# A change to a kernel

A Trainium2 kernel in raw Bass. Each change is traced through the code before it is run; then its result is given, and at the end why.

## The inputs

From the reference program:

~~~python
D_MODEL = 1024
BATCH = 1
SEQ = 512
DEPTH = 2
GLA_HEADS = 4
GLA_DK = 64
GLA_DV = 128
GLA_GATE_RANK = 16
GLA_TAU = 16.0
GLA_CHUNK = 64
MLSTM_HEADS = 4
MLSTM_DH = 128
MLSTM_CONV = 4
MLSTM_CHUNK = 64
SB_HEADS = 8
SB_DH = 64
SB_BLOCK = 128
DIL_PAIRS = ((128, 1), (512, 4), (2048, 16))
DIL_HEADS_PER_GROUP = 4
DIL_DH = 64
DIL_HEADS = len(DIL_PAIRS) * DIL_HEADS_PER_GROUP
N_REL_BUCKETS = 32
REL_MAX_DIST = 2048
D_FF = ((8 * D_MODEL + 3 * 256 - 1) // (3 * 256)) * 256
LN_EPS = 1e-5
RES_ALPHA = (2 * DEPTH) ** 0.25
OUT_BETA = (8 * DEPTH) ** -0.25
ADA_SCALE = 0.1
NEG_INF = -1e30
N_EVEN = (DEPTH + 1) // 2
N_ODD = DEPTH // 2
GLA_QK = GLA_HEADS * GLA_DK
GLA_V = GLA_HEADS * GLA_DV
ML_W = MLSTM_HEADS * MLSTM_DH
AB_SPLITS = (GLA_QK, GLA_QK, GLA_V, GLA_V, GLA_GATE_RANK, 2 * ML_W, ML_W, MLSTM_HEADS, MLSTM_HEADS, ML_W)
AB_IN = sum(AB_SPLITS)
AB_OUT = GLA_V + ML_W
SB_W = SB_HEADS * SB_DH
DIL_W = DIL_HEADS * DIL_DH
CD_IN = sum(CD_SPLITS)
def setup_inputs(seed: int = 0) -> dict:
    key = jax.random.key(seed)
    ks = jax.random.split(key, 22)
    nrm = lambda k, shape, s: jax.random.normal(k, shape, jnp.float32) * s
    d = D_MODEL
    return {
        'x': nrm(ks[0], (BATCH, SEQ, d), 1.0),
        'c': nrm(ks[1], (BATCH, d), 1.0),
        'ada_w': nrm(ks[2], (DEPTH, d, 6 * d), ADA_SCALE * d ** -0.5),
        'ada_b': nrm(ks[3], (DEPTH, 6 * d), 0.01),
        'ln_g': 1.0 + nrm(ks[4], (DEPTH, 2, d), 0.02),
        'ln_b': nrm(ks[5], (DEPTH, 2, d), 0.02),
        'ab_w_in': nrm(ks[6], (N_EVEN, d, AB_IN), d ** -0.5),
        'gla_wa_up': nrm(ks[7], (N_EVEN, GLA_GATE_RANK, GLA_QK), GLA_GATE_RANK ** -0.5),
        'gla_ba': nrm(ks[8], (N_EVEN, GLA_QK), 0.1),
        'gla_norm_g': 1.0 + nrm(ks[9], (N_EVEN, GLA_V), 0.02),
        'ml_conv_w': nrm(ks[10], (N_EVEN, MLSTM_CONV, 2 * ML_W), MLSTM_CONV ** -0.5),
        'ml_conv_b': nrm(ks[11], (N_EVEN, 2 * ML_W), 0.01),
        'ml_b_i': nrm(ks[12], (N_EVEN, MLSTM_HEADS), 0.1),
        'ml_b_f': jnp.linspace(3.0, 6.0, MLSTM_HEADS)[None, :] + nrm(ks[13], (N_EVEN, MLSTM_HEADS), 0.1),
        'ml_norm_g': 1.0 + nrm(ks[14], (N_EVEN, ML_W), 0.02),
        'ab_w_out': nrm(ks[15], (N_EVEN, AB_OUT, d), OUT_BETA * AB_OUT ** -0.5),
        'cd_w_in': nrm(ks[16], (N_ODD, d, CD_IN), d ** -0.5),
        'rel_bias': nrm(ks[17], (N_REL_BUCKETS, DIL_HEADS), 0.5),
        'cd_w_out': nrm(ks[18], (N_ODD, CD_OUT, d), OUT_BETA * CD_OUT ** -0.5),
        'ffn_w1': nrm(ks[19], (DEPTH, d, D_FF), d ** -0.5),
        'ffn_w3': nrm(ks[20], (DEPTH, d, D_FF), d ** -0.5),
        'ffn_w2': nrm(ks[21], (DEPTH, D_FF, d), OUT_BETA * D_FF ** -0.5),
    }
def setup_inputs(seed=0):
    import zlib
    import numpy as np
    out = dict(_drawn_inputs(seed))
    spreads = {}
    factors = {'ada_b': 4.543,
     'gla_wa_up': 3.403,
     'gla_ba': 8.0,
     'gla_norm_g': 141.75,
     'ml_conv_b': 8.0,
     'ml_b_i': 200.0,
     'ml_norm_g': 155.636,
     'rel_bias': 4.95}
    for name, (base, spread) in spreads.items():
        noise = np.random.default_rng([zlib.crc32(name.encode()), seed]).standard_normal(out[name].shape)
        drawn = base * np.exp(spread * noise) if base else spread * noise
        out[name] = jnp.asarray(drawn.astype(out[name].dtype))
    for name, factor in factors.items():
        out[name] = (out[name] * factor).astype(out[name].dtype)
    return out
~~~

## The kernel

This version passes the check below. Parts that the changes do not touch are left out, as marked.

~~~python
from contextlib import ExitStack
import numpy as np
import concourse.bass as bass
from concourse import mybir
ALU = mybir.AluOpType
ACT = mybir.ActivationFunctionType
F32 = mybir.dt.float32
F32R = mybir.dt.float32r
U32 = mybir.dt.uint32
P = 128
D = 1024
S = 512
KC = D // P
TB = S // P
# ... lines 15 to 18 left out
ALPHA = 4 ** 0.25
# ... lines 20 to 22 left out
SLOT = 1024
RAW = 4
RING = 4
# ... lines 26 to 76 left out
SLOTS, N_USED = slot_table()
# ... lines 78 to 94 left out
C_IDENT, C_ONE, C_ZERO, C_KEEP, C_DROP, C_TRI, C_ONES = 0, 128, 129, 130, 258, 386, 514
# ... lines 96 to 114 left out
V_C = 0
V_ADAB = V_C + KC
# ... lines 117 to 128 left out
def build_program(nc, wstream, astream, xT, vecs, const, const0, wa_up, dsel, rel, ln_rows, out):
    ctx = ExitStack()
    sems = {}
    def sem(name):
        if name not in sems:
            sems[name] = ctx.enter_context(nc.semaphore(name))
        return sems[name]
    place = [16512]
    def at(name, shape, dt=F32, offset=None):
        size = int(np.prod(shape[1:])) * 4
        size = (size + 31) // 32 * 32
        if offset is None:
# ... lines 141 to 147 stand in the diff
    raw = at("raw", [P, RAW, SLOT])
    w_hi = at("w_hi", [P, RING, SLOT], F32R)
    w_lo = at("w_lo", [P, RING, SLOT], F32R)
    ada_raw_at = place[0]
    ada_raw = at("ada_raw", [P, 2, SLOT])
    ada_acc = at("ada_acc", [P, SLOT])
    tmp = at("tmp", [P, 2, S])
    cst = at("cst", [P, C_N])
    vec = at("vec", [P, V_N])
    c_act = at("c_act", [P, KC])
    mod = at("mod", [P, 12, KC])
# ... lines 159 to 161 left out
    stats = at("stats", [P, 16, 6])
    mv = at("mv", [P, 16, 2])
    rstd = at("rstd", [P, 16])
# ... lines 165 to 168 left out
    nmr = at("nmr", [P, TB])
    warm = at("warm", [P, 1])
    arena = place[0]
    assert arena + 22528 * 4 <= 229344, arena
    def ar(name, shape, col, dt=F32):
        assert arena + (col + int(np.prod(shape[1:]))) * 4 <= 229344, (name, arena)
        return at(name, shape, dt, offset=arena + 4 * col)
    hid_hi = ar("hid_hi", [P, FC, S], 0, F32R)
    hid_lo = ar("hid_lo", [P, FC, S], FC * S, F32R)
    gate_mixer = ar("gate_mixer", [P, D], 8192)
    ln_rows2 = ar("ln_rows2", [P, 2, D], 9216)
# ... lines 180 to 186 stand in the diff
    vb = ar("vb", [P, TB, 4, 129], 6144)
    qk = ar("qk", [P, KC, S], 8208)
# ... lines 189 to 224 left out
    ps = ctx.enter_context(nc.psum_tensor("ps", [P, 8, S], F32))
    psf = ps[:].rearrange("p b n -> p (b n)")
    ident = cst[:, C_IDENT:C_IDENT + P]
    one_col = cst[:, C_ONE:C_ONE + 1]
# ... lines 229 to 250 left out
    def group(name, free0, free1):
        use(name, free0, last(name), own=2)
        use(name + "+", free1, last(name))
# ... lines 254 to 299 left out
    def tile_of(n, width=P):
        return slice(n * width, (n + 1) * width)
    eps_col = vec_eps[:]
    GLA_BANK = (4, 5, 6, 7)
    O_BANK = (4, 5, 6, 4)
# ... lines 305 to 317 left out
    def v_src(name, tb):
        part, b = (name, tb) if tb < 2 else (name + "+", tb - 2)
        bank = ps[:, pair(part) + b, :]
# ... lines 321 to 330 left out
        h, part = score_step(s)
# ... lines 332 to 340 left out
    def skew_rows(eng):
        eng.dma_start(bass.AP(skew.tensor, 0, [[P * SKEW, 12], [SKEW + 1, P], [1, F_LEN]]),
                      bass.AP(f_dram.tensor, 0, [[F_LEN, 12], [0, P], [1, F_LEN]])).then_inc(sem("skewed"), 16)
    def load_bias(eng):
        for col, g, n in ((0, 1, P), (P, 2, P), (2 * P, 0, 2 * P)):
            eng.dma_start(bt[:, :, col:col + n], skew.rearrange("(h g) q x -> g q h x", g=3)[g][:, :, P - 1:P - 1 + n]
# ... lines 347 to 352 stand in the diff
        return psf[:, 2 * S * tb:2 * S * (tb + 1)]
# ... lines 354 to 360 stand in the diff
        if name not in OUT_K:
# ... lines 362 to 364 left out
        return bass.AP(wstream.tensor, start, [[SLOT, P], [panel_size, 4], [1, 256]])
# ... lines 366 to 372 stand in the diff
        sp.dma_start(vec[:], vecs).then_inc(sem("in_vec"), 16)
        for q in range(4):
# ... lines 375 to 378 left out
            if q == 3:
                sp.dma_start(x_in[:, 0:4, :], xT[0:4 * P].rearrange("(k p) t -> p k t", p=P)).then_inc(sem("in_x0"), 16)
        sp.dma_start(raw[:, 0, :], wstream[0]).then_inc(sem("raw_landed0"), 16)
        sp.dma_start(x_in[:, 4:8, :], xT[4 * P:].rearrange("(k p) t -> p k t", p=P)).then_inc(sem("in_x1"), 16)
# ... lines 383 to 394 left out
        def gate_out(i):
            sp.wait_ge(sem("gate_ready"), i + 1)
            sp.dma_start(bass.AP(row_dram.tensor, (6 + i) * D, [[1, P], [P, KC]]), gate1[:, i, :],
# ... lines 398 to 404 stand in the diff
        def load_ada(i):
# ... lines 406 to 408 left out
        s0 = SLOTS["ffn0"][0]
        for s in range(RAW, s0):
            load(s)
            if s in ADA_AFTER:
                for k in range(KC):
                    load_ada(KC * ADA_AFTER[s] + k)
# ... lines 415 to 461 left out
        with sp.Fori(1, FC // 2) as j:
            for u in range(4):
                sp.wait_ge(sem("w_lo_ready"), 4 * j + (s1 + u - RAW + 1))
                sp.dma_start(raw[:, (s1 + u) % RAW, :], wstream[bass.ds(4 * j + (s1 + u + store_of("ffn1")), 1)].rearrange("s p n -> p (s n)")
                             ).then_inc(sem(f"raw_landed{(s1 + u) % RAW}"), 16)
        d1 = SLOTS["down1"][0]
        for i in range(FC):
# ... lines 469 to 471 left out
            if i == 8:
                sp.wait_ge(sem("slot_done"), d1)
                gate_in(3)
# ... lines 475 to 481 stand in the diff
        def split(s, slot):
# ... lines 483 to 485 left out
        assert RAW == RING
        with pool.Fori(0, N_USED // RING) as i:
            for u in range(RING):
                split(RING * i + u, u)
        for s in range(N_USED // RING * RING, N_USED):
            split(s, s % RING)
    @block.scalar
    def _(act):
        done = [0]
        def to_hi(s, slot, wait_free=True):
            act.wait_ge(sem(f"raw_landed{slot}"), 16 + 16 * (s // RAW) if isinstance(s, int) else 4 * s + (16 - 4 * slot))
            if wait_free:
                act.wait_ge(sem("slot_done"), s - RING + 1)
            nc.scalar.activation(w_hi[:, slot, :], raw[:, slot, :], ACT.Copy).then_inc(sem("w_hi_ready"), 1)
        def hi_until(n):
            for s in range(done[0], min(n, N_USED)):
                to_hi(s, s % RING, s >= RING)
            done[0] = max(done[0], min(n, N_USED))
        def ahead(name):
            hi_until(SLOTS[name][0] + SLOTS[name][1] + RING - 1)
        def hi_of_chunk(e, n):
            act.wait_ge(sem("h_tmp_ready"), e + 1)
            nc.scalar.activation(h_hi[:, n, :], tmp[:, e % 2, :], ACT.Copy).then_inc(sem("h_hi_ready"), 1)
# ... lines 509 to 512 left out
        for n in range(KC):
            hi_of_chunk(H_BASE["in"] + n, n)
# ... lines 515 to 524 stand in the diff
                wait_full(act, part, 0)
# ... lines 526 to 533 stand in the diff
        nc.scalar.activation(rows[:, 1, :], rows[:, 1, :], ACT.Ln, bias=1.0).then_inc(sem("row_act"), 1)
        ahead("va")
# ... lines 536 to 540 left out
        for p in range(2):
            act.wait_ge(step, p + 1)
            nc.scalar.activation(t1[:, p, :], t1[:, p, :], ACT.Ln, bias=1.0).then_inc(step, 1)
        for p in range(2):
            act.wait_ge(prep, 2 * p + 6)
            nc.scalar.activation(t1[:, p, :], scan_b[:, p, :], ACT.Exp, scale=1 / TAU).then_inc(step, 1)
            nc.scalar.activation(dec[:, p, :], scan_b[:, p, CHUNK - 1::CHUNK], ACT.Exp, scale=1 / TAU)
            nc.scalar.activation(t3[:, p, :], scan_b[:, p, :], ACT.Exp, scale=-1 / TAU).then_inc(step, 1)
        for p in range(2):
            act.wait_ge(prep, p + 9)
            nc.scalar.activation(t2[:, p, :], t2[:, p, :], ACT.Exp, scale=1 / TAU).then_inc(step, 1)
# ... lines 552 to 554 left out
        nc.scalar.activation(em_col, ps[:, 6, 16:32], ACT.Exp, scale=-1.0).then_inc(sem("em_ready"), 1)
        for p in range(4):
            name = f"qkb{p}"
            ahead(name)
            for b in range(2):
# ... lines 560 to 565 left out
                nc.scalar.activation(q_raw[:, ch % CONV_RING, 3:3 + S], ps[:, pair(name) + b, :], ACT.Copy).then_inc(sem("conv_in"), 1)
# ... lines 567 to 570 left out
            if p == 0:
                for k in range(2):
                    act.wait_ge(sem("kd_full"), k + 1)
                    nc.scalar.activation(kdt[:, :, k, :], ps[:, 4 + k, :].rearrange("q (t d) -> q t d", t=TB), ACT.Copy
                                         ).then_inc(sem("kd_ready"), 1)
# ... lines 576 to 581 stand in the diff
                wait_full(act, part, b)
                nc.scalar.activation(og[:, tb, col:col + S], ps[:, pair(part) + b, :], func).then_inc(sem(f"{name}_ready"), 1)
            if name == "ra":
                act.wait_ge(sem("o_done"), TB)
                nc.scalar.activation(cols[:, 5, :], mv[:, :, 1], ACT.Sqrt, bias=eps_col).then_inc(sem("std_gla"), 1)
        def ml_weights(h):
# ... lines 588 to 592 left out
            for j in range(TB):
                bias = a_col[:, j * 4 + h:j * 4 + h + 1]
# ... lines 595 to 616 left out
        nc.scalar.activation(cols[:, 4, :], cols[:, 4, :], ACT.Sqrt, bias=eps_col).then_inc(sem("ml_std"), 1)
        for n in range(KC):
            hi_of_chunk(H_BASE["cat0"] + n, n)
        def hi_of_half(i, hf, n):
            e = H_BASE[f"norm{i}"] + KC * hf + n
            act.wait_ge(sem("h_tmp_ready"), e + 1)
            nc.scalar.activation(h_hi[:, n, half_of(hf)], tmp_half(e), ACT.Copy).then_inc(sem("h_hi_ready"), 1)
        def norm(i, name, following):
            hi_until(SLOTS[name][0] + SLOTS[name][1])
            warm_sqrt()
            def normalize(tb):
# ... lines 628 to 639 stand in the diff
            for n in range(KC):
                hi_of_half(i, 0, n)
                if n == 1:
# ... lines 643 to 649 stand in the diff
        def ffn(layer):
            s0 = SLOTS[f"ffn{layer}"][0]
            f0 = uses[where[f"gate{layer}_0"]][1][0][1]
            gate = pair(f"gate{layer}_0")
            def step(j, first=False):
                for s in (4,) if first else (3, 4):
                    to_hi(4 * j + (s0 + s), (s0 + s) % RING)
# ... lines 657 to 665 left out
                for b in range(2):
                    act.wait_ge(sem("prod_ready"), 2 * j + (FC * layer + 1 + b))
                    dst = hid_hi[:, b, :] if first else hid_hi[:, bass.ds(2 * j + b, 1), :].rearrange("p o t -> p (o t)")
                    nc.scalar.activation(dst, tmp[:, b, :], ACT.Copy).then_inc(sem("hid_hi_ready"), 1)
# ... lines 670 to 676 left out
        def qk_panel(part):
# ... lines 678 to 686 left out
            nc.scalar.activation(o, src, ACT.Copy, scale=0.125 if name[0] == "q" else 1.0).then_inc(sem("qk1_act"), 1)
        for part in ("qc0", "qc1", "kc0", "kc1"):
# ... lines 689 to 695 left out
        def sb_first(h):
# ... lines 697 to 703 left out
            nc.scalar.activation(a[:], a[:], ACT.Exp, scale=-1.0).then_inc(sem("sb_act"), 1)
            act.wait_ge(sem("sb_act"), 3 * h + 2)
            nc.scalar.activation(a[:], a[:], ACT.Ln, bias=1.0).then_inc(sem("sb_act"), 1)
# ... lines 707 to 712 stand in the diff
                ahead(part)
                v_blocks(part, v_dst[part])
# ... lines 715 to 732 left out
        def dil_exp(h, kind):
            act.wait_ge(sem("nm_ready"), 1)
            for t in range(TB):
                i = nc.scalar.activation(lgs[kind][:, h, t, :], lgs[kind][:, h, t, :], ACT.Exp,
                                         bias=nm[:, kind, TB * t + h:TB * t + h + 1])
# ... lines 738 to 740 left out
        for n in range(0, 16, 2):
# ... lines 742 to 744 left out
            nc.scalar.activation(pt[:, n % 4, :], ps[:, n % 4, :], ACT.Copy).then_inc(sem("turn_act"), 1)
# ... lines 746 to 754 left out
    def _(pe):
# ... lines 756 to 760 left out
            pe.matmul(o, w_h, x_h, start=False, stop=False)
            return pe.matmul(o, w_l, x_h, start=False, stop=stop)
# ... lines 763 to 774 stand in the diff
            first = SLOTS[name][0]
            for s, v in out_free[i]:
                pe.wait_ge(sem(s), v)
            def rows_of(tb, k):
                w = (first + k) % RING
                x_hi, x_lo = x_h[:, k, tile_of(tb)], x_l[:, k, tile_of(tb)]
# ... lines 781 to 795 left out
            for tb in range(TB):
                for k in range(nk - 4, nk):
# ... lines 798 to 801 left out
                    if tb == 3:
# ... lines 803 to 808 stand in the diff
            for hf in range(2):
                part = half_of(hf)
                for q, (name, first) in enumerate(jobs):
                    if hf == 0:
                        wait_pair(pe, name)
                    for u in range(2):
                        s = first + u
                        if hf == 0:
                            slot_waits(s)
                        for b in range(2):
                            for kk in range(4):
                                k = 4 * u + kk
                                if q == 0 and b == 0:
                                    pe.wait_ge(sem("h_ready"), H_BASE[f"norm{i}"] + KC * hf + k + 1)
# ... lines 823 to 830 left out
        def panel(name, nk, x_h, x_l, ready=None):
            wait_pair(pe, name)
            first = SLOTS[name][0]
            bank = pair(name)
            for i, (k0, n) in enumerate(panel_slots(nk)):
                s = first + i
                slot_waits(s)
                for b in range(2):
                    for kk in range(n):
# ... lines 840 to 842 left out
                        m = mm3(ps[:, bank + b, :], wpart(w_hi, s, kk, b), wpart(w_lo, s, kk, b), x_h[:, k, :], x_l[:, k, :],
                                k == 0, k == nk - 1)
# ... lines 845 to 851 stand in the diff
                s = first + i
                slot_waits(s)
                for tb in range(TB):
                    part, b = (name, tb) if tb < 2 else (name + "+", tb - 2)
                    if i == 0 and tb == 2:
                        wait_pair(pe, part)
                    o = ps[:, pair(part) + b, 0:width]
                    tokens = slice(tb, S, RES) if name == "vd0" else tile_of(tb)
                    for kk in range(kk_n):
                        k = i * kk_n + kk
                        w = slice(kk * width, (kk + 1) * width)
                        start, stop = k == 0, k == KC - 1
                        pe.matmul(o, h_lo[:, k, tokens], w_hi[:, s % RING, w], start=start, stop=False)
                        pe.matmul(o, h_hi[:, k, tokens], w_hi[:, s % RING, w], start=False, stop=False)
                        m = pe.matmul(o, h_hi[:, k, tokens], w_lo[:, s % RING, w], start=False, stop=stop)
# ... lines 867 to 891 stand in the diff
            m = mm3(ps[0:96, 0, :], w_hi[:, 0, k * P:k * P + 96], w_lo[:, 0, k * P:k * P + 96], h_hi[:, k, :], h_lo[:, k, :],
# ... lines 893 to 895 left out
        pe.sem_inc(sem("slot_done"), 1)
# ... lines 897 to 903 stand in the diff
        ada_cols(2)
# ... lines 905 to 907 left out
        for k, r in ((0, 0), (1, 2)):
            for tb in range(TB):
                m = pe.transpose(ps[:, 6, 16 * k + 4 * tb:16 * k + 4 * tb + 4], rows[:, r, tile_of(tb)], ident[0:4, 0:4])
# ... lines 911 to 918 left out
        for h in range(4):
# ... lines 920 to 924 left out
            if h == 3:
                pe.wait_ge(sem("mod_ready"), 3)
# ... lines 927 to 931 left out
        def chunk_sums(p):
            for c in range(NCH - 1):
                if c == 0:
                    pe.wait_ge(*((sem("gla_p_ready"), 4) if p == 0 else (sem("st_ready"), 7)))
# ... lines 936 to 942 left out
        chunk_sums(0)
# ... lines 944 to 951 stand in the diff
                pe.wait_ge(sem("o_done"), 1)
            bank = O_BANK[tb]
            for h in range(4):
                pe.matmul(ps[:, bank, tile_of(h)], gla_p[:, h, tile_of(tb)], va[:, tb, tile_of(h)],
                          start=h == 0, stop=False, skip_group_check=True)
            for h in (0, 2, 1, 3):
# ... lines 958 to 961 left out
                for c in (2 * tb, 2 * tb + 1):
                    if c:
                        r = 64 * (c % 2)
# ... lines 965 to 971 stand in the diff
            pe.matmul(ps[:, NG_BANK[h % 2], :], mcon[0:4, M_SEL + h * P:M_SEL + (h + 1) * P], neg_g[:],
                      start=True, stop=True).then_inc(sem("ng_full"), 1)
        def ml_scores(h):
# ... lines 975 to 978 left out
            for j in range(TB):
                m = pe.matmul(psf[:, OFS[j]:OFS[j] + WID[j]], qk[:, 4 + h, tile_of(j)], qk[:, h, j * P:S],
# ... lines 981 to 993 left out
            m.then_inc(sem("num_full"), 1)
# ... lines 995 to 1001 stand in the diff
        ml_scores(1)
# ... lines 1003 to 1010 left out
        def turn_in(e, n, src, ready):
# ... lines 1012 to 1014 left out
            for tb in range(TB):
                m = pe.transpose(ps[:, 4 + n % 2, tile_of(tb)], src(tb), ident)
            m.then_inc(sem("cat_full"), 1)
        pe.wait_ge(sem("num_ready"), 4)
        for n in range(KC):
# ... lines 1020 to 1026 stand in the diff
            i = where[f"gate{layer}_0"]
            def step(j):
                for m_ in range(2):
                    bank = pair(f"gate{layer}_0") if m_ == 0 else pair(f"up{layer}_0")
# ... lines 1031 to 1045 left out
            if layer == 0:
# ... lines 1047 to 1050 left out
                pe.wait_ge(sem("mod_ready"), 10)
# ... lines 1052 to 1065 left out
        pe.wait_ge(sem("mod_ready"), 11)
# ... lines 1067 to 1092 left out
        def sb_av(h):
            c, r = h // 2, 64 * (h % 2)
            pe.wait_ge(sem("att_ready"), h + 1)
            if h == 0:
                pe.wait_ge(sem("mod_ready"), 12)
# ... lines 1098 to 1106 left out
        for i, part in enumerate(FILL):
# ... lines 1108 to 1183 left out
    def _(dve):
        chain = [0]
        V = nc.vector
        def link(ins):
            chain[0] += 1
            ins.then_inc(sem("dve_chain"), 1)
            dve.wait_ge(sem("dve_chain"), chain[0])
        def vcol(c, n=1):
            return vec[:, c:c + n]
# ... lines 1193 to 1198 left out
        def ada_slot(i, src, first):
            k = i % KC
            if first:
                if i:
                    dve.wait_ge(sem("ada_step"), i)
                V.tensor_scalar(ada_acc[:], src, c_act[:, k:k + 1], None, ALU.mult).then_inc(sem("ada_step"), 1)
            else:
# ... lines 1206 to 1214 stand in the diff
            for k in ks:
                i = KC * blk + k
                dve.wait_ge(sem(f"ada_landed{i % 2}"), 16 * ((i - 16) // 2 + 1))
                ada_slot(i, ada_raw[:, i % 2, :], k == 0)
        def gate_col(i):
            dve.wait_ge(sem("mod_ready"), (3, 6, 9, 12)[i])
            V.tensor_scalar(gate1[:, i, :], mod[:, (2, 5, 8, 11)[i], :], 1.0, None, ALU.add).then_inc(sem("gate_ready"), 1)
        def derive(i, blk_shift, blk_scale, ln):
            if ln is None:
                V.tensor_scalar(scl[:, i, :], mod[:, blk_scale, :], 1.0, None, ALU.add)
                link(V.tensor_copy(bia[:, i, :], mod[:, blk_shift, :]))
                return
            V.scalar_tensor_tensor(scl[:, i, :], mod[:, blk_scale, :], 1.0, vcol(V_LNG + ln * KC, KC), ALU.add, ALU.mult)
            link(V.scalar_tensor_tensor(bia[:, i, :], mod[:, blk_scale, :], 1.0, vcol(V_LNB + ln * KC, KC), ALU.add, ALU.mult))
            link(V.tensor_tensor(bia[:, i, :], bia[:, i, :], mod[:, blk_shift, :], ALU.add))
        dve.wait_ge(sem("c_ready"), 1)
        for blk in range(2):
# ... lines 1232 to 1238 left out
        dve.wait_ge(sem("mod_ready"), 2)
        derive(0, 0, 1, None)
        link(V.memset(eps_col, EPS))
        dve.wait_ge(sem("in_x0"), 16)
        def chunk_from(e, n, src, i):
            tmp_free(e)
            V.tensor_scalar(tmp[:, e % 2, :], src, scl[:, i, n:n + 1], bia[:, i, n:n + 1], ALU.mult, ALU.add
                            ).then_inc(sem("h_tmp_ready"), 1)
        for n in range(KC):
            if n == 4:
                dve.wait_ge(sem("in_x1"), 16)
            chunk_from(n, n, x_in[:, n, :], 0)
# ... lines 1251 to 1257 stand in the diff
        V.tensor_scalar(rows[:, 1, :], fps, vec[64:68, V_BF:V_BF + 1], 0.0, ALU.add, ALU.max)
        V.tensor_scalar(rows[:, 2, :], fps, vec[64:68, V_BF:V_BF + 1], 0.0, ALU.add, ALU.min).then_inc(sem("row_step"), 1)
# ... lines 1260 to 1264 left out
        link(V.tensor_tensor(rows[:, 2, :], rows[:, 2, :], rows[:, 1, :], ALU.subtract))
        link(V.tensor_tensor_scan(rows[:, 1, :], rows[:, 2, :], rows[:, 2, :], 0.0, ALU.add, ALU.min))
# ... lines 1267 to 1278 left out
        for p in range(2):
            V.tensor_scalar(t1[:, p, :], ps[:, 4 + p, :], vcol(V_BA + p), 0.0, ALU.add, ALU.max)
            V.tensor_scalar(t2[:, p, :], ps[:, 4 + p, :], vcol(V_BA + p), 0.0, ALU.add, ALU.min).then_inc(prep, 1)
# ... lines 1282 to 1284 left out
        for p in range(2):
# ... lines 1286 to 1288 left out
            V.tensor_tensor_scan(scan_b[:, p, :], mcon[:, M_RESET:M_RESET + S], t2[:, p, :], 0.0, ALU.mult, ALU.add).then_inc(prep, 1)
# ... lines 1290 to 1294 left out
        for p in range(2):
            dve.wait_ge(sem("prep_act"), 2 * p + 5)
            wait_full(dve, "qa", p)
            V.scalar_tensor_tensor(q_in[:, p, :], ps[:, pair("qa") + p, :], 0.125, t1[:, p, :], ALU.mult, ALU.mult).then_inc(prep, 1)
        for p in range(2):
            dve.wait_ge(sem("prep_act"), 2 * p + 6)
            wait_full(dve, "ka", p)
            V.tensor_tensor(k_in[:, p, :], ps[:, pair("ka") + p, :], t3[:, p, :], ALU.mult).then_inc(prep, 1)
            dve.wait_ge(sem("prep_act"), p + 9)
            V.tensor_tensor(tmp[:, p, :], ps[:, pair("ka") + p, :], t2[:, p, :], ALU.mult).then_inc(prep, 1)
# ... lines 1305 to 1310 left out
        def conv(p):
            for b in range(2):
# ... lines 1313 to 1323 left out
                V.scalar_tensor_tensor(y, q_raw[:, ch % CONV_RING, 0:S], tap(0), y, ALU.mult, ALU.add).then_inc(sem("conv_done"), 1)
# ... lines 1325 to 1332 left out
        def states(p):
            for c in range(NCH - 1):
                dve.wait_ge(sem("kv_full"), 2 * p + (1 if c < 4 else 2))
                if c:
                    dve.wait_ge(sem("st_ready"), 7 * p + c)
# ... lines 1338 to 1344 left out
                i.then_inc(sem("st_ready"), 1)
# ... lines 1346 to 1353 left out
        for tb in range(TB):
# ... lines 1355 to 1360 left out
            for h in range(4):
                i = V.bn_aggr(mv[:, 4 * tb + h, :], stats[:, 4 * tb + h, :])
            link(i)
            for h in range(4):
                i = V.scalar_tensor_tensor(og[:, tb, tile_of(h)], ps[:, O_BANK[tb], tile_of(h)], mv[:, 4 * tb + h, 0:1],
                                           og[:, tb, tile_of(h)], ALU.subtract, ALU.mult)
            i.then_inc(sem("o_done"), 1)
        dve.wait_ge(sem("std_gla"), 1)
        link(V.reciprocal(rstd[:], cols[:, 5, :]))
        dve.wait_ge(sem("o_done"), TB)
# ... lines 1371 to 1377 stand in the diff
            dve.wait_ge(sem("ng_full"), h + 1)
# ... lines 1379 to 1419 left out
        link(V.tensor_tensor(cols[:, 3, :].rearrange("q (h t) -> q h t", h=4), cols[:, 2, :].rearrange("q (h t) -> q h t", h=4),
                             em_col.rearrange("q (t h) -> q h t", h=4), ALU.max))
        link(V.reciprocal(cols[:, 3, :], cols[:, 3, :]))
# ... lines 1423 to 1429 stand in the diff
            o = og[:, :, S + h * P:S + (h + 1) * P]
            V.tensor_tensor(o, o, rstd[:, 4 * h:4 * h + 4].unsqueeze(2).to_broadcast([P, TB, P]), ALU.mult
                            ).then_inc(sem("og_ready"), 1)
        for n in range(KC):
# ... lines 1434 to 1436 left out
            V.tensor_scalar(tmp[:, e % 2, :], ps[:, 4 + n % 2, :], vcol(V_GN + n), None, ALU.mult).then_inc(sem("h_tmp_ready"), 1)
# ... lines 1438 to 1443 stand in the diff
            if n % 2 == 0:
                dve.wait_ge(sem("xt_full"), KC * i + 4 * hf + n // 2 + 1)
            V.tensor_scalar(tmp_half(e), turned_bank(hf, n), scl[:, i + 1, n:n + 1], bia[:, i + 1, n:n + 1], ALU.mult, ALU.add
                            ).then_inc(sem("h_tmp_ready"), 1)
        def lo_of_half(i, hf, n):
            e = H_BASE[f"norm{i}"] + KC * hf + n
            dve.wait_ge(sem("h_hi_ready"), e + 1)
            V.tensor_tensor(h_lo[:, n, half_of(hf)], tmp_half(e), h_hi[:, n, half_of(hf)].bitcast(F32), ALU.subtract
                            ).then_inc(sem("h_ready"), 1)
        def half_chunks(i, hf):
            for n in range(KC):
                tmp_of_half(i, hf, n)
                if n >= 2:
# ... lines 1457 to 1477 stand in the diff
                link(V.reciprocal(rstd[:, tb:tb + 1], cols[:, 5, tb:tb + 1]))
                V.scalar_tensor_tensor(nmr[:, tb:tb + 1], mv[:, tb, 0:1], -1.0, rstd[:, tb:tb + 1], ALU.mult, ALU.mult
# ... lines 1480 to 1495 stand in the diff
                return
            half_chunks(i, 1)
# ... lines 1498 to 1502 left out
        def ffn(layer):
            s0 = SLOTS[f"ffn{layer}"][0]
            f0 = uses[where[f"up{layer}_0"]][1][0][1]
            up = pair(f"up{layer}_0")
            def step(j, first=False):
                for b in range(2):
                    dve.wait_ge(*((sem("bank_full"), 2 * j + f0) if b == 0 else (sem("slot_done"), 4 * j + (s0 + 4))))
                    dve.wait_ge(sem("silu_ready"), 2 * j + (FC * layer + 1 + b))
                    V.tensor_tensor(tmp[:, b, :], tmp[:, b, :], ps[:, up + b, :], ALU.mult).then_inc(sem("prod_ready"), 1)
# ... lines 1512 to 1520 left out
            with dve.Fori(0, FC // 4) as it:
# ... lines 1522 to 1532 left out
                dve.wait_ge(sem("ada_cols"), it + 6)
                V.tensor_tensor(mod[:, bass.ds(it + 5, 1), :].rearrange("p o t -> p (o t)"), ps[:, 7, 0:KC],
                                vec[:, bass.ds(KC * it + (V_ADAB + 5 * KC), KC)], ALU.add).then_inc(sem("mod_ready"), 1)
# ... lines 1536 to 1541 left out
        def qk_panel(part):
# ... lines 1543 to 1548 left out
            V.tensor_scalar(o, src, 0.125 if name[0] == "q" else 1.0, None, ALU.mult).then_inc(sem("qk1_dve"), 1)
# ... lines 1550 to 1588 left out
        for i, part in enumerate(FILL):
# ... lines 1590 to 1595 left out
            else:
                if i == 3:
                    dve.wait_ge(sem("av_done"), 2)
                    V.tensor_copy(ada_acc[:, 0:S], ps[:, AV_BANK[0], :]).then_inc(sem("staged"), 1)
# ... lines 1600 to 1628 left out
        V.tensor_scalar(nm, ps[:, 4, 0:32].rearrange("q (a b) -> q a b", a=2), -1.0, None, ALU.mult).then_inc(sem("nm_ready"), 1)
# ... lines 1630 to 1655 left out
def weight_stream(w):
# ... lines 1657 to 1663 left out
    def group(name, a, kk, width):
        first, count = STAGES[name]
        for i in range(count):
            s[first + i] = tiles(a[i * kk * P:(i + 1) * kk * P], kk, width)
# ... lines 1668 to 1743 left out
~~~

## The check

Each version is built for the chip and then run in the instruction-level simulator with its race detector on. The run must end, and the outputs must be finite and agree with the reference within bounds. A version can fail by a data race, a semaphore race, a deadlock, NaN or inf, wrong values, a read of memory that it has not written, or a refusal by the build. The simulator fills memory that was never written with NaN and refuses most reads of bytes that still belong to an earlier tile. The race detector takes semaphore waits and drains, with what follows from them, as order. Queue order serves between TensorE's matmuls and transposes, except in the row-tile case below; on another engine it does not order a compute instruction's write after an earlier compute instruction's read, whatever the distance. It also counts as data races, when nothing orders them, two engines on one PSUM bank and 32-partition quadrant, reads included; two matmuls from different row tiles of one tiling mode into one bank and quadrant; and two Pool instructions in which different Q7 cores both read or both write the same 16 partitions, the cores being counted from each operand's start partition. A wait on an engine's compute instruction covers its earlier compute instructions. Most reads of SBUF or PSUM bytes last written under another tensor's name are refused, padding included.

## Change 1, to the kernel above

~~~diff
--- before.py
+++ after.py
@@ -141,7 +141,8 @@
             offset = place[0]
             place[0] += size
         return nc.alloc_sbuf_tensor_at(name, shape, dt, offset=offset)
-    xa = at("xa", [P, TB, D])
+    xa = at("xa", [P, KC, TB, P])
+    x_in = xa[:].rearrange("q n t c -> q n (t c)")
     hi_at = place[0]
     h_hi = at("h_hi", [P, KC, S], F32R)
     h_lo = at("h_lo", [P, KC, S], F32R)
@@ -180,7 +181,6 @@
     gate_ffn = at("gate_ffn", [P, KC, S], offset=hi_at)
     row_dram = nc.dram_tensor("row_scratch", (10, D), F32, kind="Internal").ap()
     ada_first = ar("ada_first", [P, 16, SLOT], 0)
-    x_in = ar("x_in", [P, KC, S], 16384)
     rows_gb = at("rows_gb", [P, 2, D], offset=hi_at + KC * S * 4)
     og = ar("og", [P, TB, D], 0)
     va = ar("va", [P, TB, S], 4096)
@@ -347,6 +347,10 @@
                           ).then_inc(sem("bt_loaded"), 16)
     def tmp_half(e):
         return tmp[:, e % 2, half_of(e // 2 % 2)]
+    def x_rows(tb):
+        return xa[:, :, tb, :]
+    def by_chunk(ap):
+        return ap.rearrange("q (n c) -> q n c", c=P)
     def half_of(hf):
         return slice(256 * hf, 256 * hf + 256)
     def y_bank(tb):
@@ -354,7 +358,8 @@
     def turned_bank(hf, n):
         return ps[:, 4 * hf + n // 2, 256 * (n % 2):256 * (n % 2) + 256]
     def gate_row(i):
-        return gate_mixer[:].rearrange("q (a x) -> q a x", a=4) if i % 2 == 0 else gate_ffn[:, 0:4, 256:512]
+        g = gate_mixer[:].rearrange("q (a x) -> q a x", a=4) if i % 2 == 0 else gate_ffn[:, 0:4, 256:512]
+        return g.rearrange("q a (b c) -> q a b c", c=P)
     def slot_source(s):
         name = next(n for n in SLOTS if SLOTS[n][0] <= s < SLOTS[n][0] + SLOTS[n][1])
         i = s - SLOTS[name][0]
@@ -366,7 +371,7 @@
     def store_of(name):
         return STAGES[name][0] - SLOTS[name][0]
     block = ctx.enter_context(nc.Block())
-    ADA_AFTER = {5: 2, 23: 3, 28: 4}
+    ADA_AFTER = {5: 2, 23: 3, 35: 4}
     ROWS_AFTER = 14
     @block.sync
     def _(sp):
@@ -398,7 +403,7 @@
                          allow_slow_non_contiguous=True).then_inc(sem(f"gate_stored{i}"), 16)
         def gate_in(i):
             sp.wait_ge(sem(f"gate_stored{i}"), 16)
-            sp.dma_start(gate_row(i), bass.AP(row_dram.tensor, (6 + i) * D, [[0, P], [256, 4], [1, 256]])).then_inc(sem("gate_landed"), 16)
+            sp.dma_start(gate_row(i).rearrange("q a b c -> q a (b c)"), bass.AP(row_dram.tensor, (6 + i) * D, [[0, P], [256, 4], [1, 256]])).then_inc(sem("gate_landed"), 16)
         def ln_in(i):
             sp.wait_ge(sem("ln_stored"), 32)
             sp.dma_start(ln_rows2[:], bass.AP(row_dram.tensor, i * D, [[0, P], [3 * D, 2], [1, D]])).then_inc(sem("ln_landed"), 16)
@@ -475,7 +480,7 @@
                 sp.dma_start(rows_gb[:], ln_rows).then_inc(sem("in_rows"), 16)
         for tb in range(TB):
             sp.wait_ge(sem("out_ready"), tb + 1)
-            sp.dma_start(out[tile_of(tb), :], xa[:, tb, :]).then_inc(sem("stored"), 16)
+            sp.dma_start(by_chunk(out[tile_of(tb), :]), x_rows(tb)).then_inc(sem("stored"), 16)
         sp.wait_ge(sem("stored"), 16 * TB)
     @block.gpsimd
     def _(pool):
@@ -515,10 +520,9 @@
             if n % 2:
                 hi_until(n // 2 + 1)
         hi_until(RING)
-        for part in range(2):
-            act.wait_ge(sem("x_turned"), part + 1)
-            for tb in range(TB):
-                nc.scalar.activation(xa[:, tb, part * S:(part + 1) * S], ps[:, 4 * part + tb, :], ACT.Copy).then_inc(sem("xa_ready"), 1)
+        def x_chunk(n):
+            act.wait_ge(sem("x_turned"), n + 1)
+            nc.scalar.activation(xa[:, n, :, :].rearrange("q t c -> q (t c)"), ps[:, 7, :], ACT.Copy).then_inc(sem("xa_ready"), 1)
         def v_blocks(name, dst):
             for tb in (0, 2):
                 part = name if tb == 0 else name + "+"
@@ -526,8 +530,8 @@
                 nc.scalar.activation(dst(tb), v_src(name, tb), ACT.Copy).then_inc(sem("v_act"), 1)
         ahead("narrow")
         wait_full(act, "narrow", 0)
-        act.wait_ge(sem("xa_ready"), KC)
         nc.scalar.activation(a_low[:], ps[0:16, pair("narrow"), :], ACT.Copy).then_inc(sem("low_ready"), 1)
+        nc.scalar.preload_act_table_set("natural_log_exp_and_others")
         act.wait_ge(sem("row_step"), 2)
         nc.scalar.activation(rows[:, 1, :], rows[:, 1, :], ACT.Exp).then_inc(sem("row_act"), 1)
         act.wait_ge(sem("row_act"), 1)
@@ -576,6 +580,9 @@
         ahead("vb")
         v_blocks("vb", v_dst["vb"])
         for name, func, col in (("ra", ACT.Silu, 0), ("ob", ACT.Sigmoid, S)):
+            for i in range(4):
+                hi_until(SLOTS[name][0] + i + RING)
+                x_chunk((0 if name == "ra" else 4) + i)
             ahead(name)
             for tb in range(TB):
                 part, b = (name, tb) if tb < 2 else (name + "+", tb - 2)
@@ -628,12 +635,11 @@
                 act.wait_ge(sem("mv_ready"), TB * i + tb + 1)
                 nc.scalar.activation(cols[:, 5, tb:tb + 1], mv[:, tb, 1:2], ACT.Sqrt, bias=eps_col).then_inc(sem("std_ready"), 1)
                 act.wait_ge(sem("nmr_ready"), TB * i + tb + 1)
-                nc.scalar.activation(xa[:, tb, :], xa[:, tb, :], ACT.Identity, scale=rstd[:, tb:tb + 1], bias=nmr[:, tb:tb + 1]
+                nc.scalar.activation(x_rows(tb), x_rows(tb), ACT.Identity, scale=rstd[:, tb:tb + 1], bias=nmr[:, tb:tb + 1]
                                      ).then_inc(sem("xh_ready"), 1)
-            for tb in range(3):
+            for tb in range(TB):
                 normalize(tb)
             if following is None:
-                normalize(3)
                 return
             n0 = SLOTS[following][0]
             hi_until(n0 + 1)
@@ -643,7 +649,6 @@
                     hi_until(n0 + 2)
                 if n == 5:
                     hi_until(n0 + 3)
-            normalize(3)
             hi_until(n0 + 4)
             for n in range(KC):
                 hi_of_half(i, 1, n)
@@ -707,6 +712,7 @@
         def sb_second(h):
             act.wait_ge(sem("tri_full"), h + 1)
             nc.scalar.activation(sb_a[h % 2][:], psf[:, sb_col(h):sb_col(h) + SC], ACT.Exp).then_inc(sem("att_exp"), 1)
+        nc.scalar.preload_act_table_set("natural_log_exp_and_others")
         sb_first(0)
         for i, part in enumerate(FILL):
             if part[0] == "v":
@@ -763,12 +769,14 @@
         def wpart(w, s, kk, b):
             return w[:, s % RING, kk * 256 + b * P:kk * 256 + (b + 1) * P]
         def turn(i, hf):
+            if i == 0 and hf == 0:
+                pe.wait_ge(sem("mod_ready"), 5)
             pe.wait_ge(sem("r_ready"), TB * i + 2 * hf + 2)
             for n in range(KC):
                 for tb in (2 * hf, 2 * hf + 1):
                     if n == 0:
                         pe.wait_ge(sem("xh_ready"), TB * i + tb + 1)
-                    m = pe.transpose(turned_bank(hf, n)[:, tile_of(tb % 2)], xa[:, tb, tile_of(n)], ident)
+                    m = pe.transpose(turned_bank(hf, n)[:, tile_of(tb % 2)], xa[:, n, tb, :], ident)
                 if n % 2:
                     m.then_inc(sem("xt_full"), 1)
         def out_rows(i, name, nk, x_h, x_l, ready, first_wait=None):
@@ -803,6 +811,9 @@
                         m.then_inc(sem("slot_done"), 1)
                 if tb < 3:
                     m.then_inc(sem("y_full"), 1)
+                if i == 0 and tb == 1:
+                    pe.wait_ge(sem("r_ready"), 1)
+                    ada_cols(4, 1)
                 if tb == 2 and i < 3:
                     turn(i, 0)
         def halves(i, jobs):
@@ -845,7 +856,7 @@
                         if b == 0 and k == nk - 1:
                             m.then_inc(sem("bank_full"), 1)
                 m.then_inc(sem("slot_done"), 1)
-        def group(name, kk_n, width):
+        def group(name, kk_n, width, beside=None):
             first, count = SLOTS[name]
             wait_pair(pe, name)
             for i in range(count):
@@ -867,25 +878,25 @@
                     if i == count - 1 and tb < TB - 1:
                         m.then_inc(sem("bank_full"), 1)
                 m.then_inc(sem("slot_done"), 1)
-        def ada_cols(blk):
+                if beside is not None:
+                    turn_x(beside + i)
+        def ada_cols(blk, bank=7):
             pe.wait_ge(sem("ada_step"), KC * (blk + 1) if isinstance(blk, int) else KC * blk + KC)
             for n in range(KC):
-                m = pe.matmul(ps[:, 7, n:n + 1], ada_acc[:, tile_of(n)], one_col, start=True, stop=True)
+                m = pe.matmul(ps[:, bank, n:n + 1], ada_acc[:, tile_of(n)], one_col, start=True, stop=True)
             m.then_inc(sem("ada_cols"), 1)
-        def turn_x(part):
-            pe.wait_ge(sem(f"in_x{part}"), 16)
+        def turn_x(n):
+            if n == 0:
+                pe.wait_ge(sem("st_ready"), 14)
+            else:
+                pe.wait_ge(sem("xa_ready"), n)
             for tb in range(TB):
-                for n in range(4):
-                    m = pe.transpose(ps[:, 4 * part + tb, tile_of(n)], x_in[:, 4 * part + n, tile_of(tb)], ident)
+                m = pe.transpose(ps[:, 7, tile_of(tb)], x_in[:, n, tile_of(tb)], ident)
             m.then_inc(sem("x_turned"), 1)
         pe.wait_ge(sem("in_const"), 16)
         ada_cols(0)
-        turn_x(0)
         pe.wait_ge(sem("mod_ready"), 1)
         ada_cols(1)
-        pe.wait_ge(sem("mod_ready"), 2)
-        turn_x(1)
-        pe.wait_ge(sem("xa_ready"), 4)
         slot_waits(0)
         for k in range(KC):
             pe.wait_ge(sem("h_ready"), H_BASE["in"] + k + 1)
@@ -897,7 +908,6 @@
         group("va", 2, S)
         pe.wait_ge(sem("in_mcon"), 32)
         pe.wait_ge(sem("low_ready"), 1)
-        pe.wait_ge(sem("xa_ready"), 8)
         for p in range(2):
             m = pe.matmul(ps[:, 4 + p, :], mcon[0:16, M_WAUP + p * P:M_WAUP + (p + 1) * P], a_low[:], start=True, stop=True)
         m.then_inc(sem("gate_full"), 1)
@@ -944,8 +954,7 @@
         panel("qkb3", KC, h_hi, h_lo)
         chunk_sums(1)
         group("vb", 2, S)
-        group("ra", 2, S)
-        ada_cols(3)
+        group("ra", 2, S, beside=0)
         pe.wait_ge(sem("st_ready"), 14)
         for tb in range(TB):
             if tb == 3:
@@ -965,7 +974,9 @@
                         m = pe.matmul(ps[r:r + 64, bank, tile_of(h)], q_in[64 * e:64 * e + 64, p, c * CHUNK:(c + 1) * CHUNK],
                                       st[64 * e:64 * e + 64, p, c - 1, :], start=False, stop=True, skip_group_check=True)
             m.then_inc(sem("o_full"), 1)
-        group("ob", 2, S)
+        group("ob", 2, S, beside=4)
+        pe.wait_ge(sem("xa_ready"), KC)
+        ada_cols(3)
         def neg_rows(h):
             if h >= 2:
                 pe.wait_ge(sem("ml_w_ready"), h - 1)
@@ -995,7 +1006,6 @@
         wait_free(pe, "ob")
         wait_free(pe, "ob+")
         pe.wait_ge(sem("o_done"), TB)
-        ada_cols(4)
         neg_rows(0)
         ml_scores(0)
         neg_rows(1)
@@ -1020,7 +1030,7 @@
             turn_in(H_BASE["cat0"] + n, n, lambda tb: og[:, tb, tile_of(n)], (sem("og_ready"), 1 if n < 4 else n - 2))
         pe.wait_ge(sem("ml_w_ready"), 4)
         pe.wait_ge(sem("ml_a_ready"), 4)
-        pe.wait_ge(sem("mod_ready"), 5)
+        pe.wait_ge(sem("mod_ready"), 4)
         out_rows(0, "out0", KC, h_hi, h_lo, ("h_ready", H_BASE["cat0"]), ("h_tmp_ready", H_BASE["cat0"] + KC))
         def ffn(layer):
             s0 = SLOTS[f"ffn{layer}"][0]
@@ -1206,9 +1216,9 @@
                 dve.wait_ge(sem("ada_step"), i)
                 V.scalar_tensor_tensor(ada_acc[:], src, c_act[:, k:k + 1], ada_acc[:], ALU.mult, ALU.add
                                        ).then_inc(sem("ada_step"), 1)
-        def mod_block(blk):
+        def mod_block(blk, bank=7):
             dve.wait_ge(sem("ada_cols"), blk + 1)
-            V.tensor_tensor(mod[:, blk, :], ps[:, 7, 0:KC], vcol(V_ADAB + blk * KC, KC), ALU.add).then_inc(sem("mod_ready"), 1)
+            V.tensor_tensor(mod[:, blk, :], ps[:, bank, 0:KC], vcol(V_ADAB + blk * KC, KC), ALU.add).then_inc(sem("mod_ready"), 1)
         def ada_block(blk, before=True, ks=range(KC)):
             if blk > 2 and before:
                 mod_block(blk - 1)
@@ -1251,7 +1261,6 @@
             if n >= 1:
                 lo_of_chunk(n - 1, n - 1)
         lo_of_chunk(KC - 1, KC - 1)
-        dve.wait_ge(sem("xa_ready"), KC)
         V.memset(vb[:, :, :, 128:129], 1.0)
         wait_full(dve, "narrow", 0)
         fps, ips = ps[64:68, 0, :], ps[32:36, 0, :]
@@ -1371,7 +1380,7 @@
         V.tensor_tensor(og[:, :, 0:S].rearrange("q t (h d) -> q t h d", h=4), og[:, :, 0:S].rearrange("q t (h d) -> q t h d", h=4),
                         rstd[:].rearrange("q (t h) -> q t h", t=TB).unsqueeze(3).to_broadcast([P, TB, 4, P]),
                         ALU.mult).then_inc(sem("og_ready"), 1)
-        ada_block(4)
+        mod_block(3)
         dve.wait_ge(sem("o_full"), TB)
         V.memset(cols[:, 2, 0:1], 0.0).then_inc(sem("pv_free"), 1)
         def masked(h):
@@ -1423,7 +1432,6 @@
         link(V.tensor_tensor(cols[:, 4, :], mv2[:, :, 1], cols[:, 3, :], ALU.mult))
         V.tensor_tensor(cols[:, 4, :], cols[:, 4, :], cols[:, 3, :], ALU.mult).then_inc(sem("ml_var"), 1)
         dve.wait_ge(sem("ml_std"), 1)
-        mod_block(4)
         link(V.reciprocal(rstd[:], cols[:, 4, :]))
         link(V.tensor_tensor(rstd[:], rstd[:], cols[:, 3, :], ALU.mult))
         for h in range(4):
@@ -1438,6 +1446,7 @@
             if n >= 1:
                 lo_of_chunk(e - 1, n - 1)
         lo_of_chunk(H_BASE["cat0"] + KC - 1, KC - 1)
+        ada_block(4, False)
         def tmp_of_half(i, hf, n):
             e = H_BASE[f"norm{i}"] + KC * hf + n
             dve.wait_ge(sem("h_ready"), max(H_BASE[f"norm{i}"], e - 3))
@@ -1457,21 +1466,23 @@
                     lo_of_half(i, hf, n - 2)
             for n in (KC - 2, KC - 1):
                 lo_of_half(i, hf, n)
+        def modulation(i):
+            dve.wait_ge(sem("mod_ready"), (5, 8, 11)[i])
+            derive(i + 1, (3, 6, 9)[i], (4, 7, 10)[i], i)
         def norm(i, name):
-            if i < 3:
-                dve.wait_ge(sem("mod_ready"), (5, 8, 11)[i])
-                derive(i + 1, (3, 6, 9)[i], (4, 7, 10)[i], i)
+            if i in (1, 2):
+                modulation(i)
             end = SLOTS[name][0] + SLOTS[name][1]
             dve.wait_ge(sem("gate_landed"), 16 * (i + 1))
             def residual(tb):
                 dve.wait_ge(*((sem("y_full"), 3 * i + tb + 1) if tb < 3 else (sem("slot_done"), end)))
-                y = y_bank(tb)
-                link(V.tensor_tensor(y.rearrange("q (a x) -> q a x", a=4), y.rearrange("q (a x) -> q a x", a=4), gate_row(i), ALU.mult))
-                ins = V.scalar_tensor_tensor(xa[:, tb, :], xa[:, tb, :], ALPHA, y, ALU.mult, ALU.add)
+                y = y_bank(tb).rearrange("q (a b c) -> q a b c", a=4, c=P)
+                link(V.tensor_tensor(y, y, gate_row(i), ALU.mult))
+                ins = V.scalar_tensor_tensor(x_rows(tb), x_rows(tb), ALPHA, by_chunk(y_bank(tb)), ALU.mult, ALU.add)
                 ins.then_inc(sem("r_ready"), 1)
                 dve.wait_ge(sem("r_ready"), TB * i + tb + 1)
                 for b in range(2):
-                    ins = V.bn_stats(stats[:, 2 * tb + b, :], xa[:, tb, b * S:(b + 1) * S])
+                    ins = V.bn_stats(stats[:, 2 * tb + b, :], xa[:, 4 * b:4 * b + 4, tb, :])
                 link(ins)
                 V.bn_aggr(mv[:, tb, :], stats[:, 2 * tb:2 * tb + 2, :].rearrange("p a b -> p (a b)")).then_inc(sem("mv_ready"), 1)
                 dve.wait_ge(sem("std_ready"), TB * i + tb + 1)
@@ -1480,16 +1491,19 @@
                                        ).then_inc(sem("nmr_ready"), 1)
             def affine(tb, rows2, done):
                 dve.wait_ge(sem("xh_ready"), TB * i + tb + 1)
-                link(V.tensor_tensor(xa[:, tb, :], xa[:, tb, :], rows2[:, 0, :], ALU.mult))
-                V.tensor_tensor(xa[:, tb, :], xa[:, tb, :], rows2[:, 1, :], ALU.add).then_inc(done, 1)
+                link(V.tensor_tensor(x_rows(tb), x_rows(tb), by_chunk(rows2[:, 0, :]), ALU.mult))
+                V.tensor_tensor(x_rows(tb), x_rows(tb), by_chunk(rows2[:, 1, :]), ALU.add).then_inc(done, 1)
             for tb in range(3):
                 residual(tb)
+                if i == 0 and tb == 0:
+                    mod_block(4, 1)
+                    modulation(0)
                 if i == 3 and tb:
                     dve.wait_ge(sem("in_rows"), 16)
                     affine(tb - 1, rows_gb, sem("out_ready"))
+            residual(3)
             if i < 3:
                 half_chunks(i, 0)
-            residual(3)
             if i == 3:
                 affine(2, rows_gb, sem("out_ready"))
                 affine(3, rows_gb, sem("out_ready"))
~~~

### Trace

1. The hunks in order.
   - `xa` becomes `[P, KC, TB, P]`, and `x_in` becomes a view of it, no longer an arena tensor at column 16384.
   - Helpers `x_rows` and `by_chunk` appear. `gate_row` gains a dimension.
   - `ADA_AFTER` moves block 4 from slot 28 to 35. The `gate_in` and `out` DMAs are reshaped.
   - ACT: eight `x_chunk(n)` copies from bank 7 run beside "ra" and "ob". Two table preloads are added. One `xa_ready` wait goes. `normalize(3)` moves up.
   - PE: `turn_x(n)` uses bank 7 inside `group`. `ada_cols(3)` goes after "ob" and `ada_cols(4, 1)` inside `out_rows(0)`. Waits on `in_x0/1`, `xa_ready` 4 and 8 and `mod_ready` 2 go, and `mod_ready` 5 becomes 4.
   - DVE: `mod_block(3)` stands alone, `ada_block(4, False)` follows cat0, `mod_block(4, 1)` and `modulation(0)` follow `residual(0)`, and `residual(3)` precedes `half_chunks(i, 0)`.

2. Layout and size. Old `xa` held 4·1024 words, and new `xa` holds 8·4·128 = 4096, so space does not grow. Chunk n of `x_in` is 512 tokens of 128 features. The transpose of `x_in[:, n, tile_of(tb)]` lands at `ps[:, 7, tile_of(tb)]`, with token on the partition and feature free. `x_chunk` copies it to `xa[:, n, tb, c]`, the element that `x_rows(tb)` and `turn` read. All uses carry the name `xa`.

3. Does the in-place copy clobber unread input? ACT writes chunk n after `x_turned` n+1, so PE has read it. DVE read it in `chunk_from`, and ACT waited on `h_tmp_ready` e+1 for each of those chunks in `hi_of_chunk`. PE lost its `in_x` waits. `turn_x(0)` waits `st_ready` 14, a DVE increment after DVE's waits on `in_x0` and `in_x1`. Ordered.

4. Bank 7 handovers.
   - `ada_cols(0)` is read by `mod_block(0)`, covered by `mod_ready` 1. `ada_cols(1)` is read by `mod_block(1)`. The next bank 7 writer, `ada_cols(2)`, waits `ada_step` 24, and block 2's DVE steps come after that read.
   - Gla scores for h=3 wait `mod_ready` 3. Their bank 7 readers are covered by `gla_p_ready` 4 and, for `turn_x(0)`, by `st_ready` 14.
   - `turn_x(1)` waits `xa_ready` 1, `turn_x(4)` waits 4, `turn_x(7)` waits 7. ACT has read the bank each time.
   - `ada_cols(3)` waits `xa_ready` 8.
   - O_BANK is (4,5,6,4), so the o matmuls leave bank 7 alone.

5. Does the mixture of `hi_until` and `x_chunk` lock up? Widths give narrow 1 slot, va 4, qa and ka 2 each, qkb 8, vb 4: "ra" is 21–24, "ob" 25–28, out0 29–36. For ra, i=0: `hi_until(25)` converts slot 24 and waits `slot_done` 21, when vb ends; `x_chunk(0)` waits `x_turned` 1, issued after slot 21. For i=3: slot 27 waits `slot_done` 24, met after slot 23. For ob, i=0: slot 28 waits 25, when ra ends. For i=3: slot 31 waits 28, met after slot 27. PE needs slot 21+i in ra and 25+i in ob, already converted. The o phase between them needs `ra_ready`, which ACT issues before it turns to ob. No cycle.

6. SP now stops in block 4 after `load(35)`. The body of `load_ada` is left out; two `ada_raw` buffers suggest that entry 34 needs step 33. DVE reaches those steps after cat0, whose chunks need no slot past 28. By step 5 slots 32–35 can be loaded once slots 28–31 are split. Slot 36 comes after `load_ada(39)`, fed by DVE steps that wait on nothing from out0. PE reaches slot 36 later. Closed.

7. `ada_acc`: block 4's first step overwrites what `ada_cols(3)` reads. `mod_block(3)` waited `ada_cols` 4 earlier on DVE. Ordered. `mod_block(3)` itself waits for PE to finish ob, which needs ACT, not a later DVE instruction.

8. With `ada_cols(4)` gone before `neg_rows(0)`, `ada_step` 40 no longer puts `mod_block(3)`'s bank 7 read before the ML matmuls. Is bank 7 written there? NG_BANK and the num banks are left out. The old code kept block 4's columns in bank 7 until after `ml_std`, so a full-width `neg_rows` bank cannot be 7. `pv_free` is incremented after `mod_block(3)`. Nothing printed shows a race.

9. `out_rows(0)`: y for tb=3 covers banks 6 and 7. `mod_ready` 4 covers `mod_block(3)`, and `h_ready` of cat0 covers the earlier DVE reads that `mod_ready` 5 used to cover.

10. `ada_cols(4, 1)` writes bank 1 after y_full 2. `r_ready` 1 comes after `residual(0)`'s read of banks 0–1. `mod_block(4, 1)` waits `ada_cols` 5. `turn(0, 0)` writes bank 1 only after `mod_ready` 5. The y groups still open are in banks 4–7, so no written bits of theirs are cleared. Could PE's wait for `r_ready` 1 lock? `residual(0)` needs y_full 1, already issued, ACT's work, and `gate_landed` 16. The SP line calling `gate_in(0)` is left out. PE then goes on to tb 2.

11. `modulation(0)` waits `mod_ready` 5 and fills scl/bia index 1 before `half_chunks(0, 0)`. `ffn` block 5 rewrites `ada_acc` after `mod_block(4, 1)`.

12. Norm order: `residual(3)` waits the final `slot_done`. PE gets there through `turn(i, 0)`, which needs only `r_ready` 4i+2 and `xh_ready` 4i+2. ACT performs all four `normalize` calls before `hi_of_half`, matching DVE. For i=3, four normalizations and four affines still match `out_ready` 1–4. ACT writes tb 3 columns and `turn(i, 0)` reads tb 0 and 1: disjoint elements, though interleaved.

13. Removed waits in the arena, DVE's and ACT's `xa_ready` KC: x_in's old bytes at 16384 are now unused by x_in. The vb memset overlies `ada_first`, whose last read is covered by `ada_step` 16, then `ada_cols` 2, which DVE awaited.

14. Operand legality. The gate multiply is `[P, 4, 2, 128]`, three free dims; the Trainium skill's vector-engine scalar-operand page describes tensor_tensor as taking three 3-D patterns. `x_rows` has two free dims. `bn_stats` now takes `[P, 4, 128]`, 512 elements; the skill does not say whether its builder accepts that. `preload_act_table_set` names a set that the skill lists with both exp and ln, but the call's existence cannot be seen.

15. Weighing. No printed line gives a race, a cycle or a wrong index. The riskiest new access is `ada_cols(4, 1)` into bank 1, closed by `pe.wait_ge(sem("r_ready"), 1)` before it and `mod_ready` 5 after it. What remains is the builder's view of the new `bn_stats` shape and preload call, and the hidden place of `gate_in(0)`. A pass is the forecast.

Verdict before the run: it passes the check (chance of passing: 79 in 100).

### Result

The version passed the check. It also gave the right result on a Trainium2 chip.

## Why change 1 passed

A near version deadlocked:

~~~text
DeadlockException: Deadlock detected!
simulate(): machine quiescent with 10 timeline(s) still parked — deadlock:
  Core 0: DVE waits for ACT, ACT waits for DVE.
  The program has branches, so an instruction said to be still to come may never run.
  Core 0: DVE is stuck at I-7461 (Reciprocal, kernel.py:1491): std_ready (Sem167) is 3 and must be >= 4. ACT I-987 (Activation, kernel.py:636) would add 1, but comes 12 instructions after I-965, where ACT is stuck; 12 more instructions would add to it.
[cut]
~~~

From that version to this one:

~~~diff
--- before.py
+++ after.py
@@ -638,8 +638,7 @@
                 nc.scalar.activation(x_rows(tb), x_rows(tb), ACT.Identity, scale=rstd[:, tb:tb + 1], bias=nmr[:, tb:tb + 1]
                                      ).then_inc(sem("xh_ready"), 1)
-            for tb in range(3):
+            for tb in range(TB):
                 normalize(tb)
             if following is None:
-                normalize(3)
                 return
             n0 = SLOTS[following][0]
@@ -651,5 +650,4 @@
                 if n == 5:
                     hi_until(n0 + 3)
-            normalize(3)
             hi_until(n0 + 4)
             for n in range(KC):
~~~

The riskiest place is the agreement between the DVE and ACT orders inside `norm`. After change 1 DVE calls `residual(3)` before `half_chunks(i, 0)`. `residual(tb)` contains `dve.wait_ge(sem("std_ready"), TB * i + tb + 1)`, so at i=0, tb=3 it needs 4. That increment comes only from ACT's `normalize(3)`. ACT's `hi_of_half(i, 0, n)` in turn waits on `h_tmp_ready`, which DVE raises in `half_chunks`. ACT must therefore run all four normalizations before its first `hi_of_half`, and `for tb in range(TB):` ahead of `normalize(tb)` makes it do so.

The near version kept `range(3)` and put `normalize(3)` after the first eight `hi_of_half` calls. Its message fits: DVE is stuck at the Reciprocal with `std_ready` at 3, needing 4, and ACT's Activation that would add 1 stands 12 instructions past where ACT is stuck. The message does not print ACT's wait; "ACT waits for DVE" makes it likely the `h_tmp_ready` wait of the first half.

The rule comes from the code and the message: each engine runs its queue in order, so two engines that wait on each other's later increments never move. PE adds no cycle: before `turn(0, 0)` its `mod_ready` 5 comes from `mod_block(4, 1)`, which DVE issues after `residual(0)`, ahead of `residual(3)`.

The trace in hindsight. The forecast was right. Step 12 decided it: "ACT performs all four `normalize` calls before `hi_of_half`, matching DVE". It did not spell out the `std_ready` 4 against `h_tmp_ready` cycle that this order prevents.

Step 12 is false where it says `turn(i, 0)` "needs only `r_ready` 4i+2 and `xh_ready` 4i+2": at i=0 it also waits `mod_ready` 5, as step 10 says.

Steps 6, 8 and 10 rested partly on left-out lines: the body of `load_ada`, NG_BANK and the call of `gate_in(0)`. The pass settles these for the simulator, and also step 14's doubts about the `bn_stats` shape and `preload_act_table_set`. The chip gave the right result in its own run.

To carry over. When a change moves one engine's stage ahead of a loop that another engine feeds, as `residual(3)` ahead of `half_chunks(i, 0)`, list both engines' waits and increments in issue order and check that the partner's matching stage moved too.
